# A change to a kernel

A Trainium2 kernel in Tile for eight cores. Each change is traced through the code before it is run; then its result is given, and at the end why.

## The inputs

From the reference program:

~~~python
D_MODEL = 1024
BATCH = 1
SEQ = 512
DEPTH = 1
RET_HEADS = 4
RET_QK_DIM = 128
RET_V_DIM = 256
RET_CHUNK = 128
RET_QK_WIDTH = RET_HEADS * RET_QK_DIM
RET_V_WIDTH = RET_HEADS * RET_V_DIM
ROPE_BASE = 10000.0
SGU_GROUPS = 4
SGU_GROUP_DIM = 256
SGU_CHUNK = 128
SGU_WIDTH = SGU_GROUPS * SGU_GROUP_DIM
IN_WIDTHS = (RET_QK_WIDTH, RET_QK_WIDTH, RET_V_WIDTH, RET_V_WIDTH, SGU_WIDTH, SGU_WIDTH, D_MODEL, D_MODEL)
IN_WIDTH = 7168
IN_SPLITS = (512, 1024, 2048, 3072, 4096, 5120, 6144)
PEER_HEADS = 8
PEER_N_KEYS = 128
PEER_N_EXPERTS = PEER_N_KEYS * PEER_N_KEYS
PEER_KEY_DIM = 256
PEER_HALF = PEER_KEY_DIM // 2
PEER_TOPK = 16
PEER_TOKEN_BLOCK = 128
N_MOD = 6
EPS = 1e-6
kernel_name = "hybrid_retention_sgu_peer_block"
_first_inputs = setup_float32
_narrow_inputs = setup_float32
~~~

The reference program's inputs, by name, type and shape, before any split over the cores:

~~~text
x: bfloat16 [1, 512, 1024]
c: bfloat16 [1, 1024]
w_ada: bfloat16 [1, 1024, 6144]
b_ada: bfloat16 [1, 6144]
norm1_g: bfloat16 [1, 1024]
w_in: bfloat16 [1, 1024, 7168]
ret_gn_g: bfloat16 [1, 1024]
sgu_ln_g: bfloat16 [1, 1024]
sgu_ln_b: bfloat16 [1, 1024]
sgu_w: bfloat16 [1, 4, 128, 128]
sgu_b: bfloat16 [1, 4, 128]
w_ret_out: bfloat16 [1, 1024, 1024]
w_sgu_out: bfloat16 [1, 1024, 1024]
w_out: bfloat16 [1, 1024, 1024]
norm2_g: bfloat16 [1, 1024]
peer_w_q: bfloat16 [1, 1024, 2048]
peer_sub_keys: bfloat16 [1, 8, 2, 128, 128]
peer_u: bfloat16 [1, 16384, 1024]
peer_v: bfloat16 [1, 16384, 1024]
final_g: bfloat16 [1024]
~~~

## The kernel

This version passes the check below.

~~~python
import math
import ml_dtypes
import numpy as np
import concourse.bass as bass
from concourse import mybir
F32 = mybir.dt.float32
BF = mybir.dt.bfloat16
U32 = mybir.dt.uint32
U16 = mybir.dt.uint16
AF = mybir.ActivationFunctionType
OP = mybir.AluOpType
AX = mybir.AxisListType
ALL = [list(range(8))]
EPS = 1e-6
NEG = -3.0e38
def input_shard_spec():
    e8 = ("core_a", "core_b", "hbm")
    e4 = ("core_a", "core_b")
    return {
        "ret_gn_g": (None, e8),
        "sgu_ln_g": (None, e8),
        "sgu_ln_b": (None, e8),
        "sgu_w": (None, e4, None, None),
        "sgu_b": (None, e4, None),
        "peer_w_q": (None, None, e8),
        "peer_sub_keys": (None, e8, None, None, None),
        "peer_u": (None, e8, None),
        "peer_v": (None, e8, None),
    }
def _tables():
    bf = ml_dtypes.bfloat16
    t = {}
    t["id_f"] = np.eye(128, dtype=np.float32)
    pos = np.arange(512, dtype=np.float32)
    inv = (10000.0 ** (-np.arange(64, dtype=np.float32) * 2.0 / 128)).astype(np.float32)
    ang = pos[:, None] * inv[None, :]
    cs = np.stack([np.cos(ang), np.sin(ang)], 1).astype(np.float32)
    t["rot"] = np.ascontiguousarray(cs.reshape(4, 128, 2, 64).transpose(1, 2, 0, 3)).astype(bf)
    gam = 1.0 - 2.0 ** (-5.0 - np.arange(4, dtype=np.float64))
    j = np.arange(128)[:, None]
    gp = np.stack([gam[r // 2] ** (pos - 256) for r in range(8)])
    gt = np.stack([gp * 128 ** -0.5, 1.0 / gp], 1).reshape(8, 2, 4, 128)
    t["gam"] = np.ascontiguousarray(gt.transpose(0, 3, 1, 2).reshape(8, 128, 8)).astype(np.float32)
    t["cb"] = np.ascontiguousarray(np.stack(
        [np.eye(128), np.tril(np.ones((128, 128)))], 1
    )).astype(np.float32).astype(bf)
    t["iota"] = np.tile(np.arange(128.0)[None], (128, 1)).astype(bf)
    sel = np.zeros((128, 8, 128), np.float32)
    for R in range(8):
        for tt in range(16):
            for b in range(8):
                sel[R * 16 + tt, b, tt * 8 + b] = 1.0
    t["sel"] = sel.astype(bf)
    m = np.arange(128)
    t["same"] = (m[:, None] // 8 == m[None, :] // 8).astype(np.float32) / 1024.0
    t["blk"] = (np.arange(8)[:, None] == m[None, :] % 8).astype(np.float32)
    return t
GROUPS = [(0, 1, 16), (1, 2, 8), (2, 3, 5), (3, 4, 4), (4, 5, 3), (5, 8, 2), (8, 16, 1)]
NC_ = 50
def kernel(tc, ins, outs):
    nc = tc.nc
    V, S, T, P, D = nc.vector, nc.scalar, nc.tensor, nc.gpsimd, nc.sync
    out = outs[0]
    tabs = {k: nc.inline_tensor(v, name="tab_" + k) for k, v in _tables().items()}
    def tt(o, a, b, op, eng=None):
        return (eng or V).tensor_tensor(out=o, in0=a, in1=b, op=op)
    def ts(o, a, s1, s2, op0, op1=None, eng=None):
        if op1 is None:
            return (eng or V).tensor_scalar(out=o, in0=a, scalar1=s1, scalar2=None, op0=op0)
        return (eng or V).tensor_scalar(out=o, in0=a, scalar1=s1, scalar2=s2, op0=op0, op1=op1)
    def act(o, i, f, **kw):
        return S.activation(out=o, in_=i, func=f, **kw)
    def mm(o, l, r, start, stop):
        return T.matmul(o, l, r, start=start, stop=stop)
    def coll(o, i, pre=None, post=None, **kw):
        with tc.collective(replica_groups=ALL, shared_outs=[o], sems=1) as cc:
            (recv,) = cc.sems
            if pre:
                pre()
            inc = cc.remote_dma_broadcast_einops(o, i, remote_sem=recv, **kw)
            if post:
                post()
            cc.wait_inc(recv, inc, acquire=[o])
    with (
        tc.sbuf_pool(name="cst", bufs=1) as cp,
        tc.sbuf_pool(name="big", bufs=1) as bp,
        tc.psum_pool(name="ps", bufs=4) as pp,
        nc.allow_non_contiguous_dma(reason="small strided vectors"),
        tc.manual_schedule(engines=None),
    ):
        cur = {}
        def at(region, name, shape, dt):
            size = int(np.prod(shape[1:])) * mybir.dt.size(dt)
            size = (size + 31) // 32 * 32
            base, end = REG[region]
            off = cur.get(region, base)
            cur[region] = off + size
            assert off + size <= end, (region, name, off + size, end)
            return bp.tile(shape, dt, name=name, offset=off)
        K = 1024
        REG = {
            "ut": (0, 32 * K),
            "p1": (32 * K, 100 * K),
            "w3": (100 * K, 148 * K),
            "px": (32 * K, 50 * K),
            "v": (32 * K, 64 * K),
            "p4": (64 * K, 84 * K),
            "rx": (148 * K, 156 * K),
            "tk": (64 * K, 70 * K),
            "fc": (96 * K, 100 * K),
            "hA": (84 * K, 92 * K),
            "ql": (92 * K, 96 * K),
        }
        def ct(name, shape, dt):
            return cp.tile(shape, dt, name=name)
        def ps(shape, dt=F32, tag="ps", bufs=None, name="pst"):
            if tag in ("pg", "pu"):
                bufs = 2
            return pp.tile(shape, dt, name=name, tag=tag, bufs=bufs)
        cT = ct("cT", [128, 8], BF)
        D.dma_start(out=cT[:], in_=ins["c"][0].rearrange("(p k) -> p k", k=8))
        x = at("p1", "x", [128, 4, 1024], BF)
        xv = ins["x"][0].rearrange("(c p) d -> p c d", p=128)
        wada1 = at("p1", "wada1", [128, 8, 256], BF)
        wa = ins["w_ada"][0].rearrange("(p k) n -> p k n", k=8)
        cb = ct("cb", [128, 2, 128], BF)
        iota = ct("iota", [128, 128], BF)
        D.dma_start(out=x[:, 0, :], in_=xv[:, 0, :])
        D.dma_start(out=cb[:], in_=tabs["cb"][:, :, :])
        D.dma_start(out=x[:, 1, :], in_=xv[:, 1, :])
        D.dma_start(out=x[:, 2, :], in_=xv[:, 2, :])
        idb, tril = cb[:, 0, :], cb[:, 1, :]
        pid = D.partition_id()
        for z in range(2):
            D.dma_start(out=wada1[:, 4 * z:4 * z + 4], in_=wa[:, 4 * z:4 * z + 4, bass.ds(pid * 256, 256)])
        bada = ct("bada", [1, 768], BF)
        D.dma_start(out=bada[:, 0:256], in_=ins["b_ada"][:, bass.ds(pid * 256, 256)])
        D.dma_start(out=x[:, 3, :], in_=xv[:, 3, :])
        grow = ct("grow", [16, 128], BF)
        for z, key in enumerate(("norm1_g", "norm2_g")):
            D.dma_start(out=grow[8 * z:8 * z + 8, :], in_=ins[key][0].rearrange("(k p) -> k p", p=128))
        junk = at("p1", "junk", [128, 2, 1024], BF)
        diag = at("p1", "diag", [128, 4, 2, 128], BF)
        w1 = at("p1", "w1", [128, 8, 512], BF)
        wi = ins["w_in"][0].rearrange("(k p) n -> p k n", p=128)
        hd = pid // 2
        def load_w1(s, off):
            D.dma_start(out=w1[:, :, s * 128:(s + 1) * 128], in_=wi[:, :, bass.ds(off, 128)])
        load_w1(0, pid * 128 + 4096)
        tri = ct("tri", [128, 128], BF)
        lnr = ct("lnr", [1, 256], BF)
        gmt = ct("gmt", [128, 2, 4], F32)
        gng = ct("gng", [128, 1], BF)
        lngb = ct("lngb", [128, 256], BF)
        lng, lnb = lngb[:, 0:128], lngb[:, 128:256]
        ws = ct("ws", [128, 128], BF)
        bs = ct("bs", [1, 128], BF)
        load_w1(1, pid * 128 + 1024)
        D.dma_start(out=lnr[:, 0:128], in_=ins["sgu_ln_g"][:, :])
        D.dma_start(out=lnr[:, 128:256], in_=ins["sgu_ln_b"][:, :])
        rot = at("p1", "rot", [128, 2, 4, 64], BF)
        w2 = at("p1", "w2", [128, 8, 512], BF)
        xl = ct("xl", [64, 1024], BF)
        wada2 = at("p1", "wada2", [128, 8, 384], BF)
        wada3 = ct("wada3", [128, 8, 128], BF)
        def loads_p1():
            D.dma_start(out=gng[:], in_=ins["ret_gn_g"].rearrange("o p -> p o"))
            load_w1(2, hd * 128)
            D.dma_start(out=gmt[:].rearrange("p a i -> p (a i)"), in_=tabs["gam"][bass.ds(pid, 1)].rearrange("o p n -> (o p) n"))
            load_w1(3, hd * 128 + 512)
            D.dma_start(out=rot[:], in_=tabs["rot"][:, :, :, :])
            D.dma_start(out=bs[:], in_=ins["sgu_b"][0])
            D.dma_start(out=w2[:, :, 0:128], in_=wi[:, :, bass.ds(pid * 128 + 3072, 128)])
            D.dma_start(out=bada[:, 256:640], in_=ins["b_ada"][:, bass.ds(pid * 384 + 2048, 384)])
            for z in range(2):
                D.dma_start(out=w2[:, 4 * z:4 * z + 4, 256:512], in_=wi[:, 4 * z:4 * z + 4, bass.ds(pid * 256 + 5120, 256)])
            D.dma_start(out=bada[:, 640:768], in_=ins["b_ada"][:, bass.ds(pid * 128 + 5120, 128)])
            D.dma_start(out=w2[:, :, 128:256], in_=wi[:, :, bass.ds(pid * 128 + 2048, 128)])
            D.dma_start(out=ws[:], in_=ins["sgu_w"][0, 0])
            for z in range(4):
                D.dma_start(out=wada2[:, 2 * z:2 * z + 2], in_=wa[:, 2 * z:2 * z + 2, bass.ds(pid * 384 + 2048, 384)])
            load_w("wsg", "w_sgu_out", 1)
        w3 = {}
        for nm, key in (("wsg", "w_sgu_out"), ("wr", "w_ret_out"), ("wo", "w_out")):
            w3[nm] = at("w3", nm, [128, 8, 1024], BF)
        wsg, wr, wo = w3["wsg"], w3["wr"], w3["wo"]
        UT = at("ut", "UT", [128, 16, 8, 128], BF)
        upv = ins["peer_u"][0].rearrange("(t p) (k d) -> p t k d", p=128, k=8)
        vpv = ins["peer_v"][0].rearrange("(t p) d -> p t d", p=128)
        ukeys = ct("ukeys", [128, 2, 128], BF)
        wq = ct("wq", [128, 8, 256], BF)
        idf = ct("idf", [128, 128], F32)
        sel = ct("sel", [128, 8, 128], BF)
        same = ct("same", [128, 128], F32)
        blk = ct("blk", [8, 128], F32)
        fgr = ct("fgr", [8, 128], BF)
        def load_w(nm, key, parts, ks=range(8)):
            src = ins[key][0].rearrange("(k p) n -> p k n", p=128)
            h = 128 // parts
            for k in ks:
                for z in range(parts):
                    D.dma_start(out=w3[nm][z * h:z * h + h, k, :], in_=src[z * h:z * h + h, k, :])
        def loads_w3():
            D.dma_start(out=xl[:], in_=ins["x"][0][bass.ds(pid * 64, 64), :])
            load_w("wr", "w_ret_out", 1)
        def loads_u():
            for z in range(2):
                for k in range(0, 8, 2):
                    D.dma_start(out=wo[:, k:k + 2, 512 * z:512 * z + 512],
                                in_=ins["w_out"][0].rearrange("(k p) n -> p k n", p=128)[:, k:k + 2, 512 * z:512 * z + 512])
            D.dma_start(out=wq[:], in_=ins["peer_w_q"][0].rearrange("(k p) n -> p k n", p=128))
            for t in range(4):
                D.dma_start(out=UT[:, t], in_=upv[:, t])
        def loads_v(Vt):
            for t in range(4, 7):
                D.dma_start(out=UT[:, t], in_=upv[:, t])
                if t == 4:
                    D.dma_start(out=ukeys[:], in_=ins["peer_sub_keys"][0, 0].rearrange("h n c -> n h c"))
            D.dma_start(out=idf[:], in_=tabs["id_f"][:, :])
            D.dma_start(out=iota[:], in_=tabs["iota"][:, :])
            D.dma_start(out=blk[:], in_=tabs["blk"][:, :])
            D.dma_start(out=fgr[:], in_=ins["final_g"].rearrange("(b n) -> b n", n=128))
            for t in range(7, 12):
                D.dma_start(out=UT[:, t], in_=upv[:, t])
            D.dma_start(out=wada3[:], in_=wa[:, :, bass.ds(pid * 128 + 5120, 128)])
            for t in range(12, 16):
                D.dma_start(out=UT[:, t], in_=upv[:, t])
            for t in range(16):
                D.dma_start(out=Vt[:, t, :], in_=vpv[:, t, :])
            D.dma_start(out=sel[:], in_=tabs["sel"][:, :, :])
            D.dma_start(out=same[:], in_=tabs["same"][:, :])
        ut_next = [0]
        def u_tiles(n, engs, both=False):
            for z in range(n):
                t = ut_next[0]
                if t >= 16:
                    return
                ut_next[0] += 1
                pu = ps([128, 8, 128], BF, tag="pg" if both and t % 2 else "pu", name="put")
                for k in range(8):
                    T.transpose(pu[:, k, :], UT[:, t, k, :], idb)
                if engs[z % len(engs)] is V:
                    V.tensor_copy(UT[:, t], pu[:])
                else:
                    act(UT[:, t], pu[:], AF.Copy)
        epst = ct("epst", [128, 1], F32)
        V.memset(epst[:], EPS)
        onesb = ct("onesb", [128, 128], BF)
        V.memset(onesb[:], 1.0)
        o256 = ct("o256", [128, 128], BF)
        V.memset(o256[:], 1.0 / 256)
        o1024 = ct("o1024", [128, 128], BF)
        V.memset(o1024[:], 1.0 / 1024)
        wsrc = ct("wsrc", [128, 512], BF)
        V.memset(wsrc[:], 0.0)
        def warm(n):
            pd = ps([128, 512], name="pd")
            for _ in range(n):
                mm(pd[:], wsrc[:, 0:128], wsrc[:], True, True)
        def rsqrt_newton(dst, src, sh, name):
            xx = ct(name + "_x", sh, F32)
            y = ct(name + "_y", sh, F32)
            a = ct(name + "_a", sh, F32)
            ts(xx[:], src, EPS, None, OP.add)
            yield
            ts(y[:].bitcast(U32), xx[:].bitcast(U32), 1, None, OP.logical_shift_right)
            yield
            ts(y[:].bitcast(U32), y[:].bitcast(U32), -1.0, float(0x5F3759DF), OP.mult, OP.add)
            yield
            for it in range(2):
                tt(a[:], xx[:], y[:], OP.mult)
                yield
                V.scalar_tensor_tensor(out=a[:], in0=a[:], scalar=-0.5, in1=y[:], op0=OP.mult, op1=OP.mult)
                yield
                V.scalar_tensor_tensor(out=(dst if it == 1 else y[:]), in0=a[:], scalar=1.5, in1=y[:],
                                       op0=OP.add, op1=OP.mult)
                yield
        def run(*gens):
            gens = list(gens)
            while gens:
                for g in list(gens):
                    if next(g, "end") == "end":
                        gens.remove(g)
        def lnexp_table():
            return S.preload_act_table_set("natural_log_exp_and_others")
        def lnexp(dst, src, bias, scale=1.0):
            act(dst, src, AF.Ln, bias=bias, scale=scale)
            act(dst, dst, AF.Exp, scale=-0.5)
        lnexp_table()
        csg = ct("csg", [128, 8], F32)
        act(csg[:], cT[:], AF.Exp, scale=-1.0)
        ca = ct("ca", [128, 8], F32)
        ts(csg[:], csg[:], 1.0, None, OP.add)
        V.reciprocal(out=csg[:], in_=csg[:])
        tt(ca[:], csg[:], cT[:], OP.mult)
        chl = ct("chl", [128, 8, 2], BF)
        V.tensor_copy(chl[:, :, 0], ca[:])
        tt(chl[:, :, 1], ca[:], chl[:, :, 0], OP.subtract)
        one0 = ct("one0", [1, 2], BF)
        V.memset(one0[:], 0.0)
        V.memset(one0[:, 0:1], 1.0)
        def mod_part(w, nb, boff, name, tag="ps"):
            pm = ps([128, nb, 2], name="pm" + name, tag=tag)
            for b in range(nb):
                for k in range(8):
                    mm(pm[:, b, :], w[:, k, b * 128:(b + 1) * 128], chl[:, k, :], k == 0, False)
                mm(pm[:, b, :], bada[:, boff + b * 128:boff + (b + 1) * 128], one0[:], False, True)
            return pm
        warm(9)
        ssq = ct("ssq", [128, 2, 4], F32)
        rst = ct("rst", [128, 4], F32)
        ngT = ct("ngT", [128, 16], F32)
        mine1 = ct("mine1", [128, 2], F32)
        hT = at("p1", "hT", [128, 8, 512], BF)
        allm = ct("allm", [128, 8, 2], F32)
        m1 = allm[:].rearrange("p r f -> p (r f)")
        s1 = m1[:, 0:8]
        a1 = ct("a1", [128, 8], F32)
        pxs = {}
        def row_sq(i):
            act(junk[:, 0, 0:512], x[:, i, 0:512], AF.Square, accum_out=ssq[:, 0, i:i + 1])
            V.scalar_tensor_tensor(out=junk[:, 1, 0:512], in0=x[:, i, 512:1024], scalar=1.0 / 1024, in1=x[:, i, 512:1024],
                                   op0=OP.mult, op1=OP.mult, accum_out=ssq[:, 1, i:i + 1])
        tot = ct("tot", [128, 4], F32)
        def row_rst(i):
            V.scalar_tensor_tensor(out=tot[:, i:i + 1], in0=ssq[:, 0, i:i + 1], scalar=1.0 / 1024, in1=ssq[:, 1, i:i + 1],
                                   op0=OP.mult, op1=OP.add)
            lnexp(rst[:, i:i + 1], tot[:, i:i + 1], epst[:])
        def row_diag(i):
            ts(diag[:, i, 0, :], idb, rst[:, i:i + 1], None, OP.mult)
            V.scalar_tensor_tensor(out=diag[:, i, 1, :], in0=idb, scalar=rst[:, i:i + 1], in1=diag[:, i, 0, :],
                                   op0=OP.mult, op1=OP.subtract)
        def x_chunk(i):
            h = i // 2
            if i % 2 == 0:
                for kp in range(4):
                    tag = "ps" if h == 0 else ("pg" if kp < 2 else "pu")
                    pxs[h, kp] = ps([128, 2, 256], name="px%d" % (4 * h + kp), tag=tag)
            o = 128 * (i % 2)
            for k in range(8):
                for z in range(2):
                    mm(pxs[h, k // 2][:, k % 2, o:o + 128], x[:, i, k * 128:(k + 1) * 128], diag[:, i, z, :],
                       z == 0, z == 1)
        def h_half(h):
            for k in range(8):
                o, i_ = hT[:, k, 256 * h:256 * h + 256], pxs[h, k // 2][:, k % 2, :]
                if k // 2 % 2 == 0:
                    act(o, i_, AF.Identity, scale=a1[:, k:k + 1], bias=s1[:, k:k + 1])
                else:
                    ts(o, i_, a1[:, k:k + 1], s1[:, k:k + 1], OP.mult, OP.add)
        row_sq(0)
        row_rst(0)
        row_sq(1)
        row_diag(0)
        row_rst(1)
        row_sq(2)
        row_diag(1)
        x_chunk(0)
        row_rst(2)
        pm1 = mod_part(wada1, 2, 0, "1", tag="pu")
        V.tensor_reduce(out=mine1[:], in_=pm1[:], axis=AX.X, op=OP.add)
        coll(allm[:], mine1[:], pre=lambda: P.tensor_copy(w1[0:1, 0, 256:258], mine1[0:1, :]), repeat="R p f -> S p R f")
        loads_p1()
        x_chunk(1)
        row_sq(3)
        row_diag(2)
        pgr = ps([128, 16], BF, name="pgr", tag="pu")
        T.transpose(pgr[:], grow[:], cb[0:16, 0, 0:16])
        row_rst(3)
        V.tensor_copy(ngT[:], pgr[:])
        row_diag(3)
        x_chunk(2)
        x_chunk(3)
        V.scalar_tensor_tensor(out=a1[:], in0=m1[:, 8:16], scalar=1.0, in1=ngT[:, 0:8], op0=OP.add, op1=OP.mult)
        h_half(0)
        h_half(1)
        gsv = at("p1", "gsv", [128, 4, 128], F32)
        stm = ct("stm", [128, 24], F32)
        st = stm[:].rearrange("p (a b) -> p a b", a=4)
        vb = at("p1", "vb", [128, 4, 128], BF)
        ra = at("p1", "ra", [128, 2, 2, 2, 64], F32)
        rb = at("p1", "rb", [128, 2, 2, 2, 64], F32)
        qk = at("p1", "qk", [128, 4, 2, 2, 64], BF)
        qs = at("p1", "qs", [128, 2, 256], F32)
        stA = ct("stA", [128, 8, 24], F32)
        for i in range(4):
            pj = ps([128, 256], name="pj")
            for k in range(8):
                mm(pj[:], hT[:, k, i * 128:(i + 1) * 128], w1[:, k, 0:256], k == 0, k == 7)
            act(gsv[:, i, :], pj[:, 0:128], AF.Gelu)
            act(vb[:, i, :], pj[:, 128:256], AF.Copy)
            V.bn_stats(out=st[:, i, :], in_=gsv[:, i, :])
        coll(stA[:], stm[:], repeat="R p f -> S p R f")
        loads_w3()
        for i in range(4):
            pj = ps([128, 256], name="pj")
            for k in range(8):
                mm(pj[:], hT[:, k, i * 128:(i + 1) * 128], w1[:, k, 256:512], k == 0, k == 7)
            z = i % 2
            for a in range(2):
                act(qs[:, z, a * 128:a * 128 + 128], pj[:, a * 128:a * 128 + 128], AF.Copy, scale=gmt[:, a, i:i + 1])
            pq = qs[:, z].rearrange("p (a h f) -> p (a h) f", a=2, h=2)
            for (dst, c) in ((ra, 0), (rb, 1)):
                tt(dst[:, z].rearrange("p a h f -> p (a h) f"), pq,
                   rot[:, c, i, :].unsqueeze(1).to_broadcast([128, 4, 64]), OP.mult)
            tt(qk[:, i, :, 0, :], ra[:, z, :, 0, :], rb[:, z, :, 1, :], OP.subtract)
            tt(qk[:, i, :, 1, :], ra[:, z, :, 1, :], rb[:, z, :, 0, :], OP.add)
        def colproj(off, name):
            pj = ps([128, 512], name=name)
            for k in range(8):
                mm(pj[:], w2[:, k, off:off + 128], hT[:, k, :], k == 0, k == 7)
            return pj
        gu = at("p1", "gu", [128, 512], F32)
        pu_ = colproj(0, "pu_")
        act(gu[:], pu_[:], AF.Gelu)
        pln = ps([128, 256], name="pln", tag="pg")
        mm(pln[:], onesb[0:1, :], lnr[:], True, True)
        act(lngb[:], pln[:], AF.Copy)
        ptri = ps([128, 128], BF, name="ptri", tag="pu")
        T.transpose(ptri[:], tril, idb)
        act(tri[:], ptri[:], AF.Copy)
        qkT = at("p1", "qkT", [128, 2, 512], BF)
        for a in (1, 0):
            pt = ps([128, 512], BF, name="pt", tag="pg" if a else "pu")
            for i in range(4):
                T.transpose(pt[:, i * 128:(i + 1) * 128], qk[:, i, a].rearrange("p h f -> p (h f)"), idb)
            V.tensor_copy(qkT[:, a, :], pt[:])
        sg = at("px", "sg", [128, 512], F32)
        gxa = at("px", "gxa", [128, 8, 2, 64], BF)
        gxb = at("px", "gxb", [128, 8, 3, 64], BF)
        def s8(ap):
            return ap.rearrange("p (s t) -> p s t", s=8)
        def gate_proj(b):
            pgt = colproj(256 + b * 128, "pgt")
            act(gxb[:, :, 1 + b, :], s8(pgt[:]), AF.Sigmoid)
        gate_proj(0)
        wsm = ct("wsm", [128, 128], BF)
        tt(wsm[:], ws[:], tril, OP.mult)
        mv = ct("mv", [128, 4, 2], F32)
        rs = ct("rs", [128, 4], F32)
        vn = at("px", "vn", [128, 4, 128], F32)
        vnb = at("px", "vnb", [128, 4, 128], BF)
        for i in range(4):
            V.bn_aggr(out=mv[:, i, :], in_=stA[:, :, i * 6:(i + 1) * 6])
        newton = rsqrt_newton(rs[:], mv[:, :, 1], [128, 4], "rns")
        for i in range(4):
            next(newton, None)
            V.scalar_tensor_tensor(out=vn[:, i, :], in0=gsv[:, i, :], scalar=mv[:, i, 0:1], in1=lng,
                                   op0=OP.subtract, op1=OP.mult)
        AT = at("px", "AT", [128, 4, 512], BF)
        pas = []
        for j in range(4):
            n = 512 - 128 * j
            pa = ps([128, 512], name="pa", tag="pg" if j % 2 == 0 else "pu")
            mm(pa[:, 0:n], qkT[:, 1, j * 128:(j + 1) * 128], qkT[:, 0, j * 128:512], True, True)
            pas.append(pa)
        pw = ps([128, 128], BF, name="pw")
        wsT = ct("wsT", [128, 128], BF)
        T.transpose(pw[:], wsm[:], idb)
        for j in range(4):
            n = 512 - 128 * j
            next(newton, None)
            tt(AT[:, j, 0:128], pas[j][:, 0:128], tri[:], OP.mult)
            if j < 3:
                act(AT[:, j, 128:n], pas[j][:, 128:n], AF.Copy)
        V.tensor_copy(wsT[:], pw[:])
        run(newton)
        for i in range(4):
            V.scalar_tensor_tensor(out=vnb[:, i, :], in0=vn[:, i, :], scalar=rs[:, i:i + 1], in1=lnb,
                                   op0=OP.mult, op1=OP.add)
        pg = colproj(128, "pg")
        py = ps([128, 512], name="py")
        for j in range(4):
            n = 512 - 128 * j
            mm(py[:, j * 128:512], vb[:, j, :], AT[:, j, 0:n], j == 0, j == 3)
        act(sg[:], pg[:], AF.Sigmoid)
        act(gxa[:, :, 1, :], s8(py[:]), AF.Copy)
        pz = ps([128, 512], name="pz")
        for i in range(4):
            mm(pz[:, i * 128:(i + 1) * 128], vnb[:, i, :], wsT[:], True, False)
            mm(pz[:, i * 128:(i + 1) * 128], onesb[0:1, :], bs[:], False, True)
        tt(gxa[:, :, 0, :], s8(pz[:]), s8(gu[:]), OP.mult)
        V.scalar_tensor_tensor(out=gxb[:, :, 0, :], in0=s8(pg[:]), scalar=gng[:, 0:1], in1=s8(sg[:]),
                               op0=OP.mult, op1=OP.mult)
        GrA = at("rx", "GrA", [128, 8, 2, 64], BF)
        GrB = at("rx", "GrB", [128, 8, 3, 64], BF)
        m2c = ct("m2c", [128, 8, 3], F32)
        Zr = GrA[:, :, 0, :]
        Yr = GrA[:, :, 1, :]
        def w8(name, dt=F32):
            return at("p4", name, [128, 8, 64], dt)
        def b64(ap):
            return ap.unsqueeze(2).to_broadcast([128, 8, 64])
        def gated(dst, po, r0):
            tt(dst.rearrange("p (r a) t -> p r a t", a=2), po[:].rearrange("p (r a) t -> p r a t", a=2),
               GrB[:, r0:r0 + 2, 1:3, :], OP.mult)
        with tc.collective(replica_groups=ALL, shared_outs=[GrA[:], GrB[:], m2c[:]], sems=3) as cc:
            inc_a = cc.remote_dma_broadcast_einops(
                GrA[:].rearrange("p r a t -> p r (a t)"), gxa[:].rearrange("p s a t -> p s (a t)"),
                remote_sem=cc.sems[0], rearrange="R p S f -> S p R f")
            cc.wait_inc(cc.sems[0], inc_a, acquire=[GrA[:]])
            gate_proj(1)
            lnexp_table()
            pm2 = mod_part(wada2, 3, 256, "2")
            mine2 = ct("mine2", [128, 3], F32)
            V.tensor_reduce(out=mine2[:], in_=pm2[:], axis=AX.X, op=OP.add)
            pxl = ps([128, 8, 64], BF, name="pxl", tag="pu")
            for k in range(8):
                T.transpose(pxl[:, k, :], xl[:, k * 128:(k + 1) * 128], cb[0:64, 0, 0:64])
            xlT = ct("xlT", [128, 8, 64], F32)
            warm(3)
            pmu = ps([128, 4, 64], name="pmu", tag="pg")
            Yv = Yr.rearrange("p (h z) t -> p h z t", z=2)
            for z in range(2):
                mm(pmu[:], o256[:], Yv[:, :, z, :], z == 0, z == 1)
            yc = w8("yc")
            ycv = yc[:].rearrange("p (h z) t -> p h z t", z=2)
            for z in range(2):
                tt(ycv[:, :, z, :], Yv[:, :, z, :], pmu[:], OP.subtract)
            ysq = w8("ysq", BF)
            act(ysq[:], yc[:], AF.Square)
            P.tensor_copy(wo[0:1, 0, 0:3], gxb[0:1, 0, :, 0])
            loads_u()
            inc_b = cc.remote_dma_broadcast_einops(
                GrB[:].rearrange("p r a t -> p r (a t)"), gxb[:].rearrange("p s a t -> p s (a t)"),
                remote_sem=cc.sems[1], rearrange="R p S f -> S p R f")
            inc_m = cc.remote_dma_broadcast_einops(m2c[:], mine2[:], remote_sem=cc.sems[2], repeat="R p f -> S p R f")
            cc.wait_inc(cc.sems[1], inc_b, acquire=[GrB[:]])
            cc.wait_inc(cc.sems[2], inc_m, acquire=[m2c[:]])
        m2 = m2c[:].rearrange("p r f -> p (r f)")
        g1, s2 = m2[:, 0:8], m2[:, 8:16]
        a2 = ct("a2", [128, 8], F32)
        def branch_b(po, z, ns):
            for n in ns:
                for k in range(8):
                    mm(po[:, n, :], wsg[:, k, (4 * z + n) * 128:(4 * z + n + 1) * 128], Zr[:, k, :], k == 0, k == 7)
        pB = [ps([128, 4, 64], name="pB") for z in range(2)]
        branch_b(pB[0], 0, range(4))
        branch_b(pB[1], 1, range(2))
        pvr = ps([128, 4, 64], name="pvr", tag="pg")
        ysv = ysq[:].rearrange("p (h z) t -> p h z t", z=2)
        for z in range(2):
            mm(pvr[:], o256[:], ysv[:, :, z, :], z == 0, z == 1)
        branch_b(pB[1], 1, range(2, 4))
        warm(3)
        rv = ct("rv", [128, 4, 64], F32)
        lnexp(rv[:], pvr[:], epst[:])
        zg = w8("zg")
        tt(zg[:], yc[:], GrB[:, :, 0, :], OP.mult)
        V.tensor_copy(xlT[:], pxl[:])
        t2 = w8("t2")
        hv = (slice(0, 4), slice(4, 8))
        for z in range(2):
            gated(t2[:, hv[z]], pB[z], 4 + 2 * z)
        za = w8("za", BF)
        zav = za[:].rearrange("p (h z) t -> p h z t", z=2)
        zgv = zg[:].rearrange("p (h z) t -> p h z t", z=2)
        for z in range(2):
            tt(zav[:, :, z, :], zgv[:, :, z, :], rv[:], OP.mult)
        t1 = w8("t1")
        mg = w8("mg", BF)
        for q in range(4):
            pA = ps([128, 2, 64], name="pA", tag=("ps", "pu", "pg", "pu")[q])
            for n in range(2):
                for k in (0, 2, 4, 6, 1, 3, 5, 7):
                    mm(pA[:, n, :], wr[:, k, (2 * q + n) * 128:(2 * q + n + 1) * 128], za[:, k, :], k == 0, k == 7)
            tt(t1[:, 2 * q:2 * q + 2], pA[:], GrB[:, q, 1:3, :], OP.mult)
            tt(mg[:, 2 * q:2 * q + 2], t1[:, 2 * q:2 * q + 2], t2[:, 2 * q:2 * q + 2], OP.add)
        x1 = ct("x1", [128, 8, 64], F32)
        xsq = w8("xsq", BF)
        h2 = w8("h2")
        pn = ps([128, 64], name="pn", tag="pu")
        V.scalar_tensor_tensor(out=a2[:], in0=m2[:, 16:24], scalar=1.0, in1=ngT[:, 8:16], op0=OP.add, op1=OP.mult)
        pO = [ps([128, 4, 64], name="pO") for z in range(2)]
        for z in range(2):
            for k in range(8):
                for n in range(4):
                    mm(pO[z][:, n, :], wo[:, k, (4 * z + n) * 128:(4 * z + n + 1) * 128], mg[:, k, :],
                       k == 0 and n == 0, k == 7 and n == 3)
        for z in range(2):
            for k in range(4 * z, 4 * z + 4):
                V.scalar_tensor_tensor(out=x1[:, k], in0=pO[z][:, k - 4 * z], scalar=g1[:, k:k + 1], in1=xlT[:, k],
                                       op0=OP.mult, op1=OP.add)
                if k % 2:
                    act(xsq[:, k - 1:k + 1], x1[:, k - 1:k + 1], AF.Square)
        for z in range(2):
            tt(h2[:, hv[z]], x1[:, hv[z]], a2[:, hv[z]].unsqueeze(2).to_broadcast([128, 4, 64]), OP.mult)
        for k in range(8):
            mm(pn[:], o1024[:], xsq[:, k, :], k == 0, k == 7)
        r2 = ct("r2", [128, 64], F32)
        lnexp(r2[:], pn[:], epst[:])
        h2b = [ct("h2b%d" % q, [128, 2, 64], BF) for q in range(4)]
        for q in range(4):
            qv = slice(2 * q, 2 * q + 2)
            tt(h2[:, qv], h2[:, qv], r2[:].unsqueeze(1).to_broadcast([128, 2, 64]), OP.mult)
            tt(h2b[q][:], h2[:, qv], s2[:, qv].unsqueeze(2).to_broadcast([128, 2, 64]), OP.add)
        hA = [at("hA", "hA%d" % q, [128, 8, 128], BF) for q in range(4)]
        with tc.collective(replica_groups=ALL, shared_outs=[hA[q][:] for q in range(4)], sems=4) as cc:
            incs = [cc.remote_dma_broadcast_einops(hA[q][:], h2b[q][:].rearrange("p k t -> p (k t)"),
                                                   remote_sem=cc.sems[q], repeat="R p f -> S p R f")
                    for q in range(4)]
            P.tensor_copy(UT[0:1, 4, 0, 0:4], h2b[3][0:1, 0, 0:4])
            for q in range(4):
                cc.wait_inc(cc.sems[q], incs[q], acquire=[hA[q][:]])
        hAk = [hA[k // 2][:].rearrange("p r (k t) -> p r k t", k=2)[:, :, k % 2, :] for k in range(8)]
        x1p = bp.tile([128, 64, 8], F32, name="x1p", offset=156 * K)
        x1q = at("fc", "x1q", [128, 4, 128], F32)
        g2c = ct("g2c", [128, 8], F32)
        gf = ct("gf", [8, 2, 128], F32)
        gfb = at("fc", "gfb", [128, 2, 128], F32)
        def const_a():
            px1 = ps([128, 4, 128], name="px1")
            for p in range(4):
                T.transpose(px1[:, p, :], x1p[:, 16 * p:16 * p + 16, :].rearrange("p t k -> p (t k)"), idf[:])
            act(x1q[:], px1[:], AF.Copy)
        def const_b():
            pm3 = mod_part(wada3, 1, 640, "3")
            mine3 = ct("mine3", [128, 1], F32)
            V.tensor_reduce(out=mine3[:], in_=pm3[:], axis=AX.X, op=OP.add)
            coll(g2c[:], mine3[:], repeat="R p f -> S p (R f)")
        def const_c():
            pgt2 = ps([8, 128], name="pgt2", tag="pu")
            T.transpose(pgt2[:], g2c[:], idf[:])
            V.tensor_copy(gf[:, 0], pgt2[:])
            V.tensor_copy(gf[:, 1], fgr[:])
        def const_d():
            pbl = ps([128, 2, 128], name="pbl", tag="pu")
            mm(pbl[:], blk[:], gf[:], True, True)
            V.tensor_copy(gfb[:], pbl[:])
        Vt = at("v", "Vt", [128, 16, 1024], BF)
        loads_v(Vt)
        warm(3)
        u_tiles(3, [S, V], True)
        warm(1)
        qhl = []
        pqs = [ps([128, 512], name="pqq") for h in range(2)]
        for kz in range(4):
            for h in range(2):
                for k in range(2 * kz, 2 * kz + 2):
                    mm(pqs[h][:].rearrange("p (r t) -> p r t", r=8), wq[:, k, h * 128:(h + 1) * 128], hAk[k],
                       k == 0, k == 7)
        pk = ps([128, 2, 128], BF, name="pk")
        for h in range(2):
            T.transpose(pk[:, h, :], ukeys[:, h, :], idb)
        keyT = ct("keyT", [128, 2, 128], BF)
        V.tensor_copy(keyT[:], pk[:])
        for h in range(2):
            qh = at("ql", "qh%d" % h, [128, 512], BF)
            ql = at("ql", "ql%d" % h, [128, 512], BF)
            act(qh[:], pqs[h][:], AF.Copy)
            tt(ql[:], pqs[h][:], qh[:], OP.subtract)
            qhl.append((qh, ql))
        psc = []
        u_tiles(2, [S])
        def scores(h):
            qh, ql = qhl[h]
            sc = ps([128, 4, 128], name="sc", tag="pg")
            for i in range(4):
                mm(sc[:, i, :], qh[:, i * 128:(i + 1) * 128], keyT[:, h, :], True, False)
                mm(sc[:, i, :], ql[:, i * 128:(i + 1) * 128], keyT[:, h, :], False, True)
            psc.append(sc)
        A = bp.tile([128, 16, 512], BF, name="A", offset=100 * K)
        Av = A[:].rearrange("p e (r t) -> p e r t", r=8)
        def s_tile(e):
            pse = ps([128, 512], name="pse")
            for k in range(8):
                mm(pse[:].rearrange("p (r t) -> p r t", r=8), UT[:, e, k, :], hAk[k], k == 0, k == 7)
            act(A[:, e, :], pse[:], AF.Gelu)
        iotaT = bp.tile([128, 128, 16], BF, name="iotaT", offset=76 * K)
        P.tensor_copy(iotaT[:], iota[:].unsqueeze(2).to_broadcast([128, 128, 16]))
        P.tensor_copy(x1p[:], x1[:].rearrange("p k t -> p t k"))
        scores(0)
        s_tile(0)
        u_tiles(2, [S])
        scores(1)
        V8 = ct("V8", [128, 2, 4, 16], F32)
        I8 = ct("I8", [128, 2, 4, 16], U32)
        Kf = ct("Kf", [128, 2, 4, 16], F32)
        w_tk = [ct("tkw%d" % z, [128, 128], F32) for z in range(2)]
        def top16i(h, i):
            s_ = psc[h][:, i, :]
            w_ = w_tk[i % 2]
            V.max(out=V8[:, h, i, 0:8], in_=s_)
            yield
            V.max_index(out=I8[:, h, i, 0:8], in_max=V8[:, h, i, 0:8], in_values=s_)
            yield
            V.match_replace(out=w_[:], in_to_replace=V8[:, h, i, 0:8], in_values=s_, imm_value=NEG)
            yield
            V.max(out=V8[:, h, i, 8:16], in_=w_[:])
            yield
            V.max_index(out=I8[:, h, i, 8:16], in_max=V8[:, h, i, 8:16], in_values=w_[:])
            yield
        for h in range(2):
            for i in (0, 2):
                run(top16i(h, i), top16i(h, i + 1))
            ts(Kf[:, h], I8[:, h], float(128 * 256 if h == 0 else 256), None, OP.mult)
        cand = at("tk", "cand", [128, 4, NC_], F32)
        ecand = at("tk", "ecand", [128, 4, NC_], F32)
        off = 0
        for (i0, i1, n) in GROUPS:
            ni = i1 - i0
            for (dst, src, eng) in ((cand, V8, V), (ecand, Kf, P)):
                o = dst[:, :, off:off + ni * n].rearrange("p a (i j) -> p a i j", j=n)
                i_ = src[:, 0, :, i0:i1].unsqueeze(3).to_broadcast([128, 4, ni, n])
                j_ = src[:, 1, :, 0:n].unsqueeze(2).to_broadcast([128, 4, ni, n])
                tt(o, i_, j_, OP.add, eng)
            off += ni * n
        t16 = ct("t16", [128, 4, 16], F32)
        cw = ct("cw", [128, 2, 64], F32)
        def top16(dst, src, z):
            V.max(out=dst[:, 0:8], in_=src)
            yield
            V.match_replace(out=cw[:, z, 0:NC_], in_to_replace=dst[:, 0:8], in_values=src, imm_value=NEG)
            yield
            V.max(out=dst[:, 8:16], in_=cw[:, z, 0:NC_])
            yield
        for i in (0, 2):
            run(top16(t16[:, i, :], cand[:, i, :], 0), top16(t16[:, i + 1, :], cand[:, i + 1, :], 1))
        for e in range(1, 4):
            s_tile(e)
            u_tiles(2, [S])
        cm = at("tk", "cm", [128, 4, NC_], F32)
        tt(cm[:], cand[:], t16[:, :, 0:1].to_broadcast([128, 4, NC_]), OP.subtract)
        msk = at("tk", "msk", [128, 4, NC_], F32)
        tt(msk[:], cand[:], t16[:, :, 15:16].to_broadcast([128, 4, NC_]), OP.is_ge)
        ex = at("tk", "ex", [128, 4, NC_], F32)
        act(ex[:], cm[:], AF.Exp)
        em = at("tk", "em", [128, 4, NC_], F32)
        tt(em[:], ecand[:], msk[:], OP.mult, P)
        tt(ex[:], ex[:], msk[:], OP.mult)
        Z = ct("Z", [128, 4], F32)
        V.tensor_reduce(out=Z[:], in_=ex[:], axis=AX.X, op=OP.add)
        V.reciprocal(out=Z[:], in_=Z[:])
        wb = at("tk", "wb", [128, 4, NC_], BF)
        tt(wb[:], ex[:], Z[:].unsqueeze(2).to_broadcast([128, 4, NC_]), OP.mult)
        wbits = at("tk", "wbits", [128, 2, 4, NC_], U16)
        ts(wbits[:, 0], wb[:].bitcast(U16), 8, None, OP.logical_shift_right)
        ts(wbits[:, 1], wb[:].bitcast(U16), 255, None, OP.bitwise_and)
        pay = ct("pay", [128, 2, 4, NC_], F32)
        PB = ct("PB", [128, 2, 4, 16], F32)
        for z in range(2):
            tt(pay[:, z], em[:], wbits[:, z], OP.add)
            for i in (0, 2):
                run(top16(PB[:, z, i, :], pay[:, z, i, :], 0), top16(PB[:, z, i + 1, :], pay[:, z, i + 1, :], 1))
        for e in range(4, 7):
            s_tile(e)
            if e == 4:
                const_b()
            u_tiles(1, [S])
        pTs = [ps([16, 512], name="pT%d" % z, tag="pu") for z in range(2)]
        pS = bp.tile([16, 2, 512], F32, name="pS", offset=144 * K)
        for z in range(2):
            for i in range(4):
                T.transpose(pTs[z][:, i * 128:(i + 1) * 128], PB[:, z, i, :], idf[:])
            V.tensor_copy(pS[:, z, :], pTs[z][:])
            if z == 0:
                s_tile(7)
        pR = ct("pR", [128, 2, 64], F32)
        coll(pR[:], pS[:], rearrange="R r a (S t) -> S (R r) a t")
        for e in range(8, 11):
            s_tile(e)
            if e == 8:
                const_a()
        pI = ct("pI", [128, 2, 64], U32)
        V.tensor_copy(pI[:], pR[:])
        k12 = ct("k12", [128, 2, 64], U32)
        ts(k12[:, 0], pI[:, 0], 15, None, OP.logical_shift_right)
        ts(k12[:, 1], pI[:, 0], 8, 127, OP.logical_shift_right, OP.bitwise_and)
        kf = ct("kf", [128, 2, 64], BF)
        V.tensor_copy(kf[:], k12[:])
        wi_ = ct("wi_", [128, 2, 64], U32)
        ts(wi_[:, 0], pI[:, 0], 255, 24, OP.bitwise_and, OP.logical_shift_left)
        ts(wi_[:, 1], pI[:, 1], 255, 16, OP.bitwise_and, OP.logical_shift_left)
        wt = ct("wt", [128, 64], F32)
        tt(wt[:].bitcast(U32), wi_[:, 0], wi_[:, 1], OP.bitwise_or)
        wtb = ct("wtb", [128, 64], BF)
        V.tensor_copy(wtb[:], wt[:])
        Gqs = []
        def bvt(ap):
            return ap.unsqueeze(1).to_broadcast([128, 128, 16])
        def g_piece(p):
            t0 = p * 16
            o1 = bp.tile([128, 128, 16], BF, name="o1_%d" % p, offset=(148 if p % 2 == 0 else 80) * K)
            o2 = bp.tile([128, 128, 16], BF, name="o2_%d" % p, offset=(152 if p % 2 == 0 else 92) * K)
            tt(o2[:], iotaT[:], bvt(kf[:, 1, t0:t0 + 16]), OP.is_equal)
            tt(o1[:], iotaT[:], bvt(kf[:, 0, t0:t0 + 16]), OP.is_equal)
            tt(o1[:], o1[:], bvt(wtb[:, t0:t0 + 16]), OP.mult)
            Gs = bp.tile([128, 8, 16, 16], BF, name="Gs%d" % p, offset=(116 + 4 * p) * K)
            for q in range(4):
                pG = ps([128, 4, 128], name="pG", tag="pg" if q % 2 == 0 else "pu")
                for u in range(4):
                    mm(pG[:, u, :], o2[:, :, q * 4 + u], o1[:, :, q * 4 + u], True, True)
                act(Gs[:, :, :, q * 4:q * 4 + 4].rearrange("p s k t -> p t (s k)"), pG[:], AF.Copy)
            Gq = bp.tile([128, 8, 16, 16], BF, name="Gq%d" % p, offset=(132 + 4 * p) * K)
            coll(Gq[:].rearrange("p r k t -> p r (k t)"), Gs[:].rearrange("p s k t -> p s (k t)"),
                 rearrange="R p S f -> S p R f")
            Gqs.append(Gq)
        s_tile(11)
        g_piece(0)
        s_tile(12)
        s_tile(13)
        g_piece(1)
        s_tile(14)
        g_piece(2)
        s_tile(15)
        g_piece(3)
        lnexp_table()
        outv = out[0].rearrange("(r q t) (b n) -> q (t b) r n", r=8, q=4, n=128)
        Cps, Ors, x2s, fos, frs = [], [], [], [], {}
        def c_piece(p):
            Cp = bp.tile([128, 16, 8, 16], BF, name="Cp%d" % p, offset=(4 * p if p else 70) * K)
            for z in range(2):
                ez = slice(8 * z, 8 * z + 8)
                tt(Cp[:, ez], Av[:, ez, :, p * 16:p * 16 + 16],
                   Gqs[p][:, :, ez, :].rearrange("p r k t -> p k r t"), OP.mult)
            Cps.append(Cp)
        def v_piece(p, hooks):
            po = [ps([128, 512], name="po%d" % z) for z in range(2)]
            for e in range(16):
                for z in range(2):
                    mm(po[z][:], Cps[p][:, e].rearrange("p r t -> p (r t)"), Vt[:, e, z * 512:(z + 1) * 512],
                       e == 0, e == 15)
                if e in hooks:
                    hooks[e]()
            Os = bp.tile([128, 1024], BF, name="Os%d" % p, offset=(24 + 2 * p) * K)
            act(Os[:, 0:512], po[0][:], AF.Copy)
            V.tensor_copy(Os[:, 512:1024], po[1][:])
            Or = bp.tile([128, 1024], BF, name="Or%d" % p, offset=(84 + 2 * p) * K)
            coll(Or[:], Os[:], rearrange="R (S p) n -> S (R p) n")
            Ors.append([Or[:, b * 128:(b + 1) * 128] for b in range(8)])
        def v_last(p, hooks):
            Ors.append([])
            cols = [(0, 512), (512, 256), (768, 256)]
            OsA = bp.tile([128, 768], BF, name="OlA", offset=(24 + 2 * p) * K)
            OrA = bp.tile([128, 768], BF, name="OrlA", offset=(84 + 2 * p) * K)
            OsB = ct("OlB", [128, 256], BF)
            OrB = ct("OrlB", [128, 256], BF)
            po = [ps([128, n], name="po%d" % z) for z, (c0, n) in enumerate(cols)]
            def cols_mm(z, e):
                c0, n = cols[z]
                mm(po[z][:], Cps[p][:, e].rearrange("p r t -> p (r t)"), Vt[:, e, c0:c0 + n], e == 0, e == 15)
            for z in range(2):
                for e in range(16):
                    cols_mm(z, e)
                    if (z, e) in hooks:
                        hooks[z, e]()
                    if (z, e) == (1, 1):
                        V.tensor_copy(OsA[:, 0:512], po[0][:])
            fr = frs[p - 1]
            with tc.collective(replica_groups=ALL, shared_outs=[OrA[:], OrB[:]], sems=2) as cc:
                act(OsA[:, 512:768], po[1][:], AF.Copy)
                inc_a = cc.remote_dma_broadcast_einops(OrA[:], OsA[:], remote_sem=cc.sems[0], rearrange="R (S p) n -> S (R p) n")
                for e in range(16):
                    cols_mm(2, e)
                act(OsB[:], po[2][:], AF.Copy)
                inc_b = cc.remote_dma_broadcast_einops(OrB[:], OsB[:], remote_sem=cc.sems[1], rearrange="R (S p) n -> S (R p) n")
                P.tensor_copy(fr[0:1, 0, 0:1], fr[0:1, 0, 0:1])
                cc.wait_inc(cc.sems[0], inc_a, acquire=[OrA[:]])
                cc.wait_inc(cc.sems[1], inc_b, acquire=[OrB[:]])
            D.dma_start(out=outv[p - 1], in_=fr[:])
            Ors[p] += [OrA[:, b * 128:(b + 1) * 128] for b in range(6)]
            Ors[p] += [OrB[:, b * 128:(b + 1) * 128] for b in range(2)]
        def f_sum(p):
            Or = Ors[p]
            pf = ps([128, 128], name="pf", tag="pu")
            for b in range(8):
                mm(pf[:], sel[:, b, :], Or[b], b == 0, b == 7)
            x2 = ct("x2_%d" % p, [128, 128], F32)
            tt(x2[:], pf[:], gfb[:, 0, :], OP.mult)
            tt(x2[:], x2[:], x1q[:, p, :], OP.add)
            sj = cp.tile([128, 128], F32, name="sj", bufs=1)
            sa = ct("sa%d" % p, [128, 1], F32)
            V.scalar_tensor_tensor(out=sj[:], in0=x2[:], scalar=1.0, in1=x2[:], op0=OP.mult, op1=OP.mult,
                                   accum_out=sa[:])
            x2s.append((x2, sa))
        def f_out(p):
            fr = bp.tile([128, 8, 128], BF, name="fr%d" % p, offset=(16 + 2 * p) * K)
            coll(fr[:], fos[p][:], repeat="R p f -> S p R f")
            frs[p] = fr
            if p != 2:
                D.dma_start(out=outv[p], in_=fr[:])
        def f_norm(p, send=True):
            x2, sa = x2s[p]
            pss = ps([128, 1], name="pss", tag="pg")
            mm(pss[:], same[:], sa[:], True, True)
            rr = ct("rr%d" % p, [128, 1], F32)
            lnexp(rr[:], pss[:], epst[:])
            fo = ct("fo%d" % p, [128, 128], BF)
            V.scalar_tensor_tensor(out=fo[:], in0=x2[:], scalar=rr[:, 0:1], in1=gfb[:, 1, :],
                                   op0=OP.mult, op1=OP.mult)
            fos.append(fo)
            if send:
                f_out(p)
        def f_last(p):
            x2, sa = x2s[p]
            pss = ps([128, 1], name="pss", tag="pg")
            mm(pss[:], same[:], sa[:], True, True)
            rr = ct("rr%d" % p, [128, 1], F32)
            fo = ct("fo%d" % p, [128, 128], BF)
            fr = bp.tile([128, 8, 128], BF, name="fr%d" % p, offset=(16 + 2 * p) * K)
            hs = [slice(0, 64), slice(64, 128)]
            with tc.collective(replica_groups=ALL, shared_outs=[fr[:]], sems=2) as cc:
                lnexp(rr[:], pss[:], epst[:])
                V.scalar_tensor_tensor(out=fo[:], in0=x2[:], scalar=rr[:, 0:1], in1=gfb[:, 1, :],
                                       op0=OP.mult, op1=OP.mult)
                incs = [cc.remote_dma_broadcast_einops(fr[h], fo[h], remote_sem=cc.sems[z], repeat="R p f -> S p R f")
                        for z, h in enumerate(hs)]
                for z, h in enumerate(hs):
                    cc.wait_inc(cc.sems[z], incs[z], acquire=[fr[h]])
            for h in hs:
                D.dma_start(out=outv[p][h], in_=fr[h])
        c_piece(0)
        c_piece(1)
        for p in range(4):
            hooks = {}
            if p:
                hooks = {5: lambda q=p - 1: f_sum(q), 8: lambda q=p - 1: f_norm(q)}
            if p == 0:
                hooks = {3: lambda: c_piece(2), 6: lambda: c_piece(3), 9: const_c, 12: const_d}
            if p < 3:
                v_piece(p, hooks)
        v_last(3, {(0, 10): lambda: f_sum(2), (0, 15): lambda: f_norm(2)})
        f_sum(3)
        f_last(3)
~~~

## The check

Each version is built for the chip and then run in the instruction-level simulator with its race detector on. The run must end, and the outputs must be finite and agree with the reference within bounds. A version can fail by a data race, a semaphore race, a deadlock, NaN or inf, wrong values, a read of memory that it has not written, or a refusal by the build. The simulator fills memory that was never written with NaN and refuses most reads of bytes that still belong to an earlier tile. Tile gives a tile its slot at its first write; tiles of one tag take their slots in the order in which the code first writes them, while other ready work may be reordered; a deadlock over slots is found when the kernel is built. The race detector takes semaphore waits and drains, with what follows from them, as order. Queue order serves between TensorE's matmuls and transposes, except in the row-tile case below; on another engine it does not order a compute instruction's write after an earlier compute instruction's read, whatever the distance. It also counts as data races, when nothing orders them, two engines on one PSUM bank and 32-partition quadrant, reads included; two matmuls from different row tiles of one tiling mode into one bank and quadrant; and two Pool instructions in which different Q7 cores both read or both write the same 16 partitions, the cores being counted from each operand's start partition. A wait on an engine's compute instruction covers its earlier compute instructions. Most reads of SBUF or PSUM bytes last written under another tensor's name are refused, padding included.

## Change 1, to the kernel above

~~~diff
--- before.py
+++ after.py
@@ -607,6 +607,8 @@
         x1q = at("fc", "x1q", [128, 4, 128], F32)
         g2c = ct("g2c", [128, 8], F32)
         gf = ct("gf", [8, 2, 128], F32)
+        g2d = nc.dram_tensor("g2d", [8, 128], F32).ap()
+        g2b = ct("g2b", [128, 1024], F32)
         gfb = at("fc", "gfb", [128, 2, 128], F32)
         def const_a():
             px1 = ps([128, 4, 128], name="px1")
@@ -627,6 +629,8 @@
             pbl = ps([128, 2, 128], name="pbl", tag="pu")
             mm(pbl[:], blk[:], gf[:], True, True)
             V.tensor_copy(gfb[:], pbl[:])
+            D.dma_start(out=g2d[:], in_=gf[:, 0])
+            D.dma_start(out=g2b[:], in_=g2d[:].flatten().unsqueeze(0).to_broadcast([128, 1024]))
         Vt = at("v", "Vt", [128, 16, 1024], BF)
         loads_v(Vt)
         warm(3)
@@ -845,14 +849,14 @@
                     if (z, e) in hooks:
                         hooks[z, e]()
                     if (z, e) == (1, 1):
-                        V.tensor_copy(OsA[:, 0:512], po[0][:])
+                        tt(OsA[:, 0:512], po[0][:], g2b[:, 0:512], OP.mult)
             fr = frs[p - 1]
             with tc.collective(replica_groups=ALL, shared_outs=[OrA[:], OrB[:]], sems=2) as cc:
-                act(OsA[:, 512:768], po[1][:], AF.Copy)
+                tt(OsA[:, 512:768], po[1][:], g2b[:, 512:768], OP.mult)
                 inc_a = cc.remote_dma_broadcast_einops(OrA[:], OsA[:], remote_sem=cc.sems[0], rearrange="R (S p) n -> S (R p) n")
                 for e in range(16):
                     cols_mm(2, e)
-                act(OsB[:], po[2][:], AF.Copy)
+                tt(OsB[:], po[2][:], g2b[:, 768:1024], OP.mult)
                 inc_b = cc.remote_dma_broadcast_einops(OrB[:], OsB[:], remote_sem=cc.sems[1], rearrange="R (S p) n -> S (R p) n")
                 P.tensor_copy(fr[0:1, 0, 0:1], fr[0:1, 0, 0:1])
                 cc.wait_inc(cc.sems[0], inc_a, acquire=[OrA[:]])
@@ -863,11 +867,15 @@
         def f_sum(p):
             Or = Ors[p]
             pf = ps([128, 128], name="pf", tag="pu")
+            if p == 3:
+                mm(pf[:], idf[:], x1q[:, p, :], True, False)
             for b in range(8):
-                mm(pf[:], sel[:, b, :], Or[b], b == 0, b == 7)
-            x2 = ct("x2_%d" % p, [128, 128], F32)
-            tt(x2[:], pf[:], gfb[:, 0, :], OP.mult)
-            tt(x2[:], x2[:], x1q[:, p, :], OP.add)
+                mm(pf[:], sel[:, b, :], Or[b], b == 0 and p < 3, b == 7)
+            x2 = pf
+            if p < 3:
+                x2 = ct("x2_%d" % p, [128, 128], F32)
+                tt(x2[:], pf[:], gfb[:, 0, :], OP.mult)
+                tt(x2[:], x2[:], x1q[:, p, :], OP.add)
             sj = cp.tile([128, 128], F32, name="sj", bufs=1)
             sa = ct("sa%d" % p, [128, 1], F32)
             V.scalar_tensor_tensor(out=sj[:], in0=x2[:], scalar=1.0, in1=x2[:], op0=OP.mult, op1=OP.mult,
~~~

### Trace

1. The hunks, in order.
 - Hunk 1 adds the DRAM tensor `g2d` [8,128] F32 and the constant `g2b` [128,1024] F32 (4096 bytes per partition, pool `cst`).
 - Hunk 2 adds two sync DMAs in `const_d`: `gf[:, 0]` to `g2d`, then `g2d` broadcast into `g2b`.
 - Hunk 3, in `v_last`, turns three copies out of `po[0..2]` (tag `ps`) into VectorE multiplies by slices of `g2b`. Two of them move from ScalarE to VectorE.
 - Hunk 4, in `f_sum`, gives p == 3 a first fp32 matmul of `idf` and `x1q[:, 3]` into `pf` (tag `pu`), moves the start flag to it, and sets `x2 = pf` with no SBUF copy. For p < 3 the old path stays. No explicit semaphore count changes.

2. Is there room for `g2b`? Explicit offsets in `big` end at `x1p`: 156 K + 64*8*4 = 158 K = 161792 bytes. The `cst` tiles, rounded to 32 bytes, add up as follows.
 - `cT` through `fgr`: 16992.
 - `epst` through `wsrc`: 18816 running.
 - Through `tot`: 19232. Through `m2c`: 20864. Through `h2b`: 27328.
 - Through `tkw`: 31488. Through `wtb`: 37088.
 - With `OlB`, `OrlB`, `x2_0..3`, `sj`, `sa`, `rr`, `fo`: 41952.
 The old total is 203744. The change adds 4096 and drops `x2_3` (512), giving 207328. The Trainium skill's page "SBUF — State Buffer" gives about 208 KiB usable. About 5500 bytes remain, so it fits.

3. Are the indices of `g2b` right? `mine3` on core r holds column 5120 + 128r + p of the modulation on partition p. The broadcast gives `g2c[p, r]`, and the transpose gives `gf[r, 0, p]`. `g2d` flattened is therefore gate[128r + p], in plain column order, and every partition of `g2b` holds all 1024 values. `OsA[:, 0:512]` uses 0:512, `OsA[:, 512:768]` uses 512:768, and `OsB` uses 768:1024, which matches `cols = [(0, 512), (512, 256), (768, 256)]`. The gate is the same on every core, so multiplying before the sum over cores equals multiplying after it, apart from bf16 rounding of a scaled value. The values agree.

4. Is `g2b` written before it is read? `const_c` runs at `12`'s predecessor hook `9: const_c` of p = 0 and writes `gf`; `12: const_d` issues both DMAs. The first read is in `v_last(3)` at (1, 1), two whole pieces later in code order. The second DMA reads DRAM bytes the first one writes. Queue order on sync does not order them, so a completion wait between them is needed. Tile tracks read-after-write by access history and generates semaphores; whether `g2d`, made by `nc.dram_tensor(...).ap()`, is in that history is not in the printed lines. This stays an unsettled possibility, not a finding. `gf` itself has no later writer.

5. Are the new multiplies legal? Each has one PSUM input (`po[z]`), one SBUF input (`g2b`) and an SBUF bf16 output, all starting at partition 0. At (1, 1), VectorE reads `po[0]` while TensorE writes `po[1]`. The four `ps` slots are separate banks, so there is no conflict. `po[2]` is read after its e == 15 matmul through Tile's dependency. The moved instructions keep their place ahead of `inc_a` and `inc_b`. No fault here.

6. The accumulation in `f_sum(3)`. The first matmul is `mm(pf[:], idf[:], x1q[:, p, :], True, False)`; it starts the group over [128,128], 512 bytes of one bank. Then b = 0 has start = `b == 0 and p < 3` = False, b = 3 False/False, and b = 7 stop = True. For p = 0..2, b = 0 has start True as before. `idf` and `x1q` are both fp32, the same kind of pairing as `mm(pbl[:], blk[:], gf[:], True, True)`, and the output is fp32. Identity times `x1q` gives the residual in the layout (t b) by n that the old `tt(x2[:], x2[:], x1q[:, p, :], OP.add)` used. The sum in `pf` is residual plus gated output. It closes.

7. Who reads `x2 = pf`? The next instruction in `f_sum(3)` is `V.scalar_tensor_tensor(out=sj[:], in0=x2[:], scalar=1.0, in1=x2[:], op0=OP.mult, op1=OP.mult, ...)`. With x2 = `pf`, both in0 and in1 are tensor operands in PSUM. Is that an operand set VectorE can take? The page "PSUM — Partial Sum Buffer" says a VectorE instruction may take at most one tensor input from PSUM, and that given two the chip reads the second as zeros with no error of its own. Only pointer scalars and the match-value pairs are exempt, and scalar 1.0 is an immediate, so neither exemption covers this line. Being the same address twice does not make it one input. This is an illegal operand pair, present on every schedule.

8. What follows if it were let through: the products are 0, `sa` = 0, `pss` = 0, `rr` = (1e-6)^-0.5 = 1000, and `fo` is 1000 times x2 times the final gain. That is finite and far from the reference in the last quarter of each core's 64 tokens. So the line ends in a refusal when built, or in wrong values if nothing checks it.

9. Any use of the same pairing elsewhere? `row_sq` squares `x` in SBUF, `gxb[:, :, 0, :]` takes `pg` (PSUM) with `sg` (SBUF), and `x1` takes `pO` with `xlT`. None pairs two PSUM tensors, so the printed code gives no evidence that the pairing is accepted.

10. The second reader, in `f_last(3)`: in0 = `pf`, scalar `rr[:, 0:1]` in SBUF, in1 = `gfb[:, 1, :]` in SBUF. One PSUM input, legal. `pss` uses tag `pg`, so it does not take `pf`'s `pu` slot, and no later `pu` tile is written. No deadlock over slots.

11. Weighing: the squared-sum line with both inputs in PSUM is certain. The DRAM bounce order through `g2d` is only possible. The rule is a static property of operand memory spaces, so it is met first as the instruction is built, and the forecast is a refusal. Wrong values are the alternative if the builder has no such check, since the chip itself gives no error.

Verdict before the run: the build refuses it (chance of passing: 9 in 100).

### Result

The version was refused by the build.

~~~text
AssertionError: scalar_tensor_tensor: in0 and in1 cannot both be in PSUM; an instruction reads at most one non-scalar input from PSUM (copy one to SBUF first)
~~~

## Trying a fix

Step 7 found this fault: `in0` and `in1` in the message are both `x2[:]`, which is `pf` when p == 3. A repair must square `pf` through one PSUM input; ScalarE's `AF.Square` with `accum_out` does so without restoring the copy that the change removed.

~~~diff
--- before.py
+++ after.py
@@ -879,6 +879,9 @@
             sj = cp.tile([128, 128], F32, name="sj", bufs=1)
             sa = ct("sa%d" % p, [128, 1], F32)
-            V.scalar_tensor_tensor(out=sj[:], in0=x2[:], scalar=1.0, in1=x2[:], op0=OP.mult, op1=OP.mult,
-                                   accum_out=sa[:])
+            if p == 3:
+                act(sj[:], x2[:], AF.Square, accum_out=sa[:])
+            else:
+                V.scalar_tensor_tensor(out=sj[:], in0=x2[:], scalar=1.0, in1=x2[:], op0=OP.mult, op1=OP.mult,
+                                       accum_out=sa[:])
             x2s.append((x2, sa))
         def f_out(p):
~~~

The activation reads `pf` once and sums the squares into fp32 `sa`, as `row_sq` already does with `x`. It adds no tile. VectorE reads `pf` again only in `f_last`, after `rr`, which follows from `sa`, so the two engines do not meet in the bank. The remaining risk is a second fault behind the refusal: the two DMAs through `g2d` need a completion wait, and no printed line shows one. That weighs moderately against a pass. Chance of passing: 80 in 100.

The patched version passed the check.

The run confirms that no build check, race or wrong value stands behind the refusal, the two DMAs through `g2d` included; the patched version was not run on a chip. The patch cures the fault for the check. It keeps the gate multiplies, the residual matmul and `x2 = pf`, and gives up only VectorE's place for the last square. The printed code shows no other such pair to mend.

## Why change 1 failed

The deciding rule is that a VectorE instruction may take at most one non-scalar input from PSUM. It comes from the Trainium skill's "PSUM — Partial Sum Buffer", and the builder asserts it for the operands as they are traced, whatever the schedule or data. Before the change, `x2 = ct("x2_%d" % p, [128, 128], F32)` put the sum in SBUF for all four pieces, which protected the line.

On a chip. The build refuses this version, so no program exists and nothing reaches a chip.

The trace in hindsight. The forecast was right, and step 7 decided it. Step 11 chose refusal over wrong values on the assumption that the builder checks operand memory spaces; the run bears that out. Step 4's open doubt, the read of `g2d` after its write, rested on tracking by Tile that is not printed. The patched version keeps both DMAs and the check reports no race there, which settles it for the check only. The gate multiplies and the residual matmul of steps 3, 5 and 6 pass unchanged.

To carry over. When a change makes a name that held an SBUF copy stand for the PSUM tile itself, recheck every later VectorE instruction that uses the name, counting its tensor inputs from PSUM; a self-product counts as two.
